# A change to a kernel

A Trainium2 kernel in Tile. Each change is traced through the code before it is run; then its result is given, and at the end why.

## The inputs

From the reference program:

~~~python
D_MODEL = 1024
BATCH = 1
SEQ = 128
DEPTH = 1
DEC_BATCH = 1
DEC_SEQ = 512
PAST_LEN = 128
GRID_W = 64
HEAD_DIM = 64
A_HEADS = 8
A_KV_HEADS = 2
B_HEADS = 8
A_WIDTH = A_HEADS * HEAD_DIM
A_KV_WIDTH = A_KV_HEADS * HEAD_DIM
B_WIDTH = B_HEADS * HEAD_DIM
D_FF = 4 * D_MODEL
WIN_H = 8
WIN_W = 16
Q_BLOCK = 128
ROPE_BASE = 10000.0
ROPE_PAIRS = HEAD_DIM // 4
RMS_EPS = 1e-6
N_MOD = 6
IN_SPLITS = (A_WIDTH, A_KV_WIDTH, A_KV_WIDTH, B_WIDTH, B_WIDTH, B_WIDTH, D_MODEL, D_MODEL)
IN_WIDTH = sum(IN_SPLITS)
SPLIT_POINTS = tuple(int(i) for i in np.cumsum(IN_SPLITS)[:-1])
NEG_INF = -1e30
kernel_name = 'hybrid_dit_gqa_natten_prefix_step'
_drawn_inputs = setup_inputs
def setup_inputs(seed: int = 0) -> dict:
    key = jax.random.key(seed)
    ks = jax.random.split(key, 24)
    nrm = jax.random.normal
    f32 = jnp.float32
    d = D_MODEL
    return {
        'x_prompt': nrm(ks[0], (BATCH, SEQ, d), f32),
        'x_sample': nrm(ks[1], (DEC_BATCH, DEC_SEQ, d), f32),
        'cache_a_k': nrm(ks[2], (DEC_BATCH, DEPTH, PAST_LEN, A_KV_HEADS, HEAD_DIM), f32),
        'cache_a_v': nrm(ks[3], (DEC_BATCH, DEPTH, PAST_LEN, A_KV_HEADS, HEAD_DIM), f32),
        'cache_b_k': nrm(ks[4], (DEC_BATCH, DEPTH, PAST_LEN, B_HEADS, HEAD_DIM), f32),
        'cache_b_v': nrm(ks[5], (DEC_BATCH, DEPTH, PAST_LEN, B_HEADS, HEAD_DIM), f32),
        'c': nrm(ks[6], (DEC_BATCH, d), f32),
        'c_ctx': nrm(ks[7], (d,), f32),
        'w_mod': nrm(ks[8], (DEPTH, d, N_MOD * d), f32) * (0.5 * d ** -0.5),
        'b_mod': nrm(ks[9], (DEPTH, N_MOD * d), f32) * 0.01,
        'norm1_g': 1.0 + 0.01 * nrm(ks[10], (DEPTH, d), f32),
        'norm2_g': 1.0 + 0.01 * nrm(ks[11], (DEPTH, d), f32),
        'w_in': nrm(ks[12], (DEPTH, d, IN_WIDTH), f32) * d ** -0.5,
        'q_norm_g': 1.0 + 0.01 * nrm(ks[13], (DEPTH, HEAD_DIM), f32),
        'k_norm_g': 1.0 + 0.01 * nrm(ks[14], (DEPTH, HEAD_DIM), f32),
        'nat_bias': nrm(ks[15], (DEPTH, B_HEADS, 2 * WIN_H - 1, 2 * WIN_W - 1), f32) * 0.1,
        'w_br_a': nrm(ks[16], (DEPTH, A_WIDTH, d), f32) * A_WIDTH ** -0.5,
        'w_br_b': nrm(ks[17], (DEPTH, B_WIDTH, d), f32) * B_WIDTH ** -0.5,
        'w_out': nrm(ks[18], (DEPTH, d, d), f32) * d ** -0.5,
        'w_mlp_in': nrm(ks[19], (DEPTH, d, D_FF), f32) * d ** -0.5,
        'w_mlp_out': nrm(ks[20], (DEPTH, D_FF, d), f32) * D_FF ** -0.5,
        'final_norm_g': 1.0 + 0.01 * nrm(ks[21], (d,), f32),
    }
def setup_inputs(seed=0):
    import zlib
    import numpy as np
    out = dict(_drawn_inputs(seed))
    spreads = {}
    factors = {'cache_a_k': 8.0,
     'cache_a_v': 8.0,
     'cache_b_k': 5.364,
     'cache_b_v': 4.339,
     'b_mod': 3.775,
     'norm1_g': 6.096,
     'norm2_g': 8.0,
     'q_norm_g': 8.0,
     'k_norm_g': 5.818,
     'nat_bias': 8.0,
     'final_norm_g': 5.519}
    for name, (base, spread) in spreads.items():
        noise = np.random.default_rng([zlib.crc32(name.encode()), seed]).standard_normal(out[name].shape)
        drawn = base * np.exp(spread * noise) if base else spread * noise
        out[name] = __import__('jax').numpy.asarray(drawn.astype(out[name].dtype))
    for name, factor in factors.items():
        out[name] = (out[name] * factor).astype(out[name].dtype)
    return out
~~~

## The kernel

This version passes the check below. Parts that the changes do not touch are left out, as marked.

~~~python
import math
from contextlib import ExitStack
import numpy as np
import concourse.bass as bass
import concourse.tile as tile
from concourse import mybir
from concourse._compat import with_exitstack
F32 = mybir.dt.float32
F32R = mybir.dt.float32r
AF = mybir.ActivationFunctionType
OP = mybir.AluOpType
AX = mybir.AxisListType
P = 128
NT = 640
HT = 320
KT = 8
EPS = 1e-6
FIRST = (4, 0, 5)
AFILL = (21, 29, 1, 10, 2, 6, 3, 14, 22)
BFILL = (30, 11, 7, 15, 12, 8, 16, 13, 9, 17)
GATES = (21, 29, 22, 30)
# ... lines 22 to 28 stand in the diff
QO = 0
QD = 0
QG = 1
# ... lines 32 to 39 stand in the diff
Q0P = 0
RL = 1
OU = 1800
MG = 2
W2P = 2
WARM = (15, 3, 2, 5, 0, 0, 3)
NMS = 9
W0P = 0
WAH = (4, 6)
NST = 3
NB = 4
NU = 6
NR = 5
BLKPOOL = (("A12", "A22"), ())
AUTO = (0, 0)
# ... lines 55 to 57 left out
LOTAIL = tuple(("S4", n) for n in range(4))
NSUM = (1, 2)
TP = 4
TQ = 2
P3 = 8
# ... lines 63 to 65 left out
HALVES = (slice(0, HT), slice(HT, NT))
@with_exitstack
def trunk_layer(ctx: ExitStack, tc: tile.TileContext, xT, small_in, wmodA, wmodB, tabs, cacheK, cacheV, bias,
                w_in, w_br, w_out, w1, w2, yT, akT, avT, bkT, bvT):
    nc = tc.nc
    PE, ACT, DVE = nc.tensor, nc.scalar, nc.vector
    MISC = nc.gpsimd
    DQ = (nc.gpsimd, nc.sync, nc.scalar)
    cst = ctx.enter_context(tc.tile_pool(name="cst", bufs=1))
    sp = ctx.enter_context(tc.tile_pool(name="sp", bufs=1))
    wp = ctx.enter_context(tc.tile_pool(name="wp", bufs=1))
    hp_ = ctx.enter_context(tc.tile_pool(name="hp", bufs=1))
    banks = ExitStack()
    ctx.callback(banks.close)
    BANKS = {"pp": {"g": 2, "s": 3, "t": 2, "o": 1}, "pa": {"S": 2, "t": 2, "o": 1, "g": 1}}
    psum = {}
    def open_banks(kind, name):
        banks.close()
        psum["p"] = banks.enter_context(tc.tile_pool(name=name, bufs=1, space=bass.MemoryType.PSUM, reuse_waits="tile"))
        psum["n"], psum["kind"] = BANKS[kind], kind
    open_banks("pp", "pp")
    phase = ExitStack()
    ctx.callback(phase.close)
    cur = {}
    def open_phase(name, nu):
        phase.close()
        cur["p"] = phase.enter_context(tc.tile_pool(name=name, bufs=1, reuse_waits="tile"))
        cur["nu"] = nu
        return cur["p"]
    def u(name, dt=F32):
        return cur["p"].tile([P, NT], dt, tag="u", bufs=cur["nu"], name=name)
    def h_pair(name):
        return tuple(hp_.tile([P, NT], F32R, tag="h", bufs=16, name=name + x) for x in "hl")
    def o_tile(name, dt=F32):
# ... lines 100 to 107 stand in the diff
        return psum["p"].tile([P, 512], F32, tag=tag, bufs=psum["n"][tag], name=name)
    def ps_g():
        return ps_("g", "pg")
    def ps_2():
        return psum["p"].tile([P, 2, 512], F32, tag="S", bufs=2, name="pss")
    def ps_s():
        return ps_("s", "pss") if "s" in psum["n"] else ps_2()[:, 0]
    def ps_t():
        return ps_("t", "pt")
    def ps_o():
        return ps_("o", "po")
    def r32(ap):
        return ap.bitcast(F32)
    ACT.preload_act_table_set("natural_log_exp_and_others")
    p0 = open_phase("p0", 9)
# ... lines 123 to 133 left out
    DVE.tensor_scalar(qg, qk_g[:, 0:1], 0.125, None, op0=OP.mult)
    MS, W0S = {}, {}
    def mod_load(f, qs=range(2)):
        for q in qs:
            st = p0.tile([P, 1024], F32, tag="ms", bufs=NMS, name="ms")
            nc.sync.dma_start(st, wmodA[f, :, q * 1024:(q + 1) * 1024])
            MS[f, q] = st
    def w0_load(q):
        for n in FIRST:
            W0S[n, q] = p0.tile([P, 256], F32, tag="ws", bufs=6, name="ws")
            nc.sync.dma_start(W0S[n, q], w_in[n][:, q * 256:(q + 1) * 256])
    xs = []
    def x_load(i):
        x = p0.tile([P, 2, NT], F32, tag="x2", bufs=4, name=f"x{i}")
        nc.sync.dma_start(x, xT[:, 2 * i:2 * i + 2, :])
        xs.extend(x[:, j] for j in range(2))
# ... lines 150 to 153 left out
    mod_load(0, (1,))
    w0_load(0)
    mod_load(1)
    sc_e = cst.tile([P, KT, 2], F32, name="sc_e")
    dr = ctx.enter_context(tc.tile_pool(name="dr", bufs=1, space=bass.MemoryType.DRAM))
    silu = dr.tile([2, KT, P], F32, name="silu")
    b1 = cst.tile([P, 48], F32, name="b1")
    DVE.tensor_scalar(b1, bm, 1.0, None, op0=OP.add)
    def sq_add(acc, x, f, sl):
        q = acc if f == 0 else u("sq")
        ACT.activation(q[:, sl], x[:, sl], AF.Square)
        if 0 < f < KT - 1:
# ... lines 166 to 172 stand in the diff
        ACT.activation(rstd[:, sl], rstd[:, sl], AF.Exp, scale=-0.5)
    def w_order():
        for n in AFILL:
            yield ("in", n), w_in[n]
        for n in BFILL:
            yield ("in", n), w_in[n]
        for n in range(KT):
            for key, src in ((("in", 18 + n), w_in[18 + n]), (("in", 26 + n), w_in[26 + n]), (("br", n), w_br[n])):
                if key[0] == "br" or key[1] not in GATES:
# ... lines 182 to 189 stand in the diff
        todo = later if todo is None else todo
        n = len(todo)
        for f in todo[:n]:
            f()
        del todo[:n]
    class Weights:
        def __init__(self):
            self.order = list(w_order())
            self.pos = {k: i for i, (k, _) in enumerate(self.order)}
            self.st, self.t = {}, {}
            self.nd = self.nc = self.live = self.busy = 0
            self.extra = False
        def feed(self):
            while self.nd < len(self.order) and self.busy < NST:
                key, src = self.order[self.nd]
                self.st[key] = st = wp.tile([P, KT, P], F32, tag="st", bufs=NST, name="wst")
                nc.sync.dma_start(st, src.rearrange("p (k n) -> p k n", k=KT))
                self.busy += 1
                self.nd += 1
        def conv(self):
            self.feed()
            key, src = self.order[self.nc]
            self.busy -= 1
            st = self.st.pop(key)
            if key in EXTRA:
                self.extra = True
                hi, lo = (dp.tile([P, KT, P], F32R, tag="w4" + x, bufs=1, name="w4") for x in "hl")
            else:
                hi, lo = (wp.tile([P, KT, P], F32R, tag="w" + x, bufs=3, name="w" + x) for x in "hl")
# ... lines 219 to 221 left out
            if key in LOSET:
                ACT.activation(lo, r32(hi), AF.Copy, scale=-1.0)
                nc.gpsimd.dma_start(lo, src.bitcast(F32R).rearrange("p (k n) -> p k n", k=KT), accum_op=OP.add)
            elif key in WPOOLSET:
                for ks in (slice(0, 4), slice(4, KT)) if key[0] == "in" else (slice(0, KT),):
                    nc.gpsimd.tensor_sub(lo[:, ks], st[:, ks], r32(hi[:, ks]))
            else:
                for ks in (slice(0, 4), slice(4, KT)) if key[0] == "in" else (slice(0, KT),):
                    DVE.tensor_sub(lo[:, ks], st[:, ks], r32(hi[:, ks]))
            self.t[self.nc] = (hi, lo)
            self.nc += 1
        def get(self, *key):
            i = self.pos[key]
            while self.nc <= i:
                self.conv()
            return self.t.pop(i)
        def done(self, *key):
            if key in EXTRA:
                self.extra = False
            else:
                self.live -= 2
            self.ahead()
        def ahead(self):
            while self.nc < len(self.order):
                key = self.order[self.nc][0]
                if key in EXTRA and self.extra:
                    return
                if key not in EXTRA and self.live + 2 > 6:
                    return
                self.conv()
# ... lines 252 to 259 stand in the diff
        wh, wl = w
        xh, xl = x[xk]
        sl = HALVES[h]
        PE.matmul(ps, wh[:, k], xh[:, sl], start=first, stop=False)
        PE.matmul(ps, wh[:, k], xl[:, sl], start=False, stop=False)
        PE.matmul(ps, wl[:, k], xh[:, sl], start=False, stop=last)
    def gemm(ps, w, x, h, ks=range(KT)):
        ks = list(ks)
        for i, k in enumerate(ks):
            gemm_k(ps, w, x, h, k, i if len(ks) < KT else k, i == 0, i == len(ks) - 1)
    def split(dst, src, sl=slice(None)):
        ACT.activation(dst[0][:, sl], src[:, sl], AF.Copy)
        DVE.tensor_sub(dst[1][:, sl], src[:, sl], r32(dst[0][:, sl]))
    SEGS = {0: ((slice(0, P), 0), (slice(P, HT), 1)), 1: ((slice(HT, NT), 1),),
            2: ((slice(0, P), 0), (slice(P, NT), 1))}
    def modulate(todo, rstd, h, between=None):
        todo = [(dst, x, s, sh, u("xm")) for dst, x, s, sh in todo]
        for dst, x, s, sh, t in todo:
            for sl, g in SEGS[h]:
                DVE.scalar_tensor_tensor(t[:, sl], x[:, sl], s[:, g:g + 1], rstd[:, sl], op0=OP.mult, op1=OP.mult)
        if between:
            between()
        for dst, x, s, sh, t in todo:
            for sl, g in SEGS[h]:
                ACT.activation(dst[0][:, sl], t[:, sl], AF.Identity, bias=sh[:, g:g + 1])
        for dst, x, s, sh, t in todo:
            for sl, g in SEGS[h]:
                DVE.scalar_tensor_tensor(dst[1][:, sl], t[:, sl], sh[:, g:g + 1], r32(dst[0][:, sl]),
                                         op0=OP.add, op1=OP.subtract)
# ... lines 289 to 293 left out
    H1, rows, ss, xm, rstd = [], {}, {}, {}, u("rstd")
    def warm(n):
        for _ in range(n):
# ... lines 297 to 320 left out
        for sl, g in SEGS[2] if f else SEG0:
# ... lines 322 to 326 left out
        for sl, g in segs or SEGS[2]:
            ACT.activation(H1[f][0][:, sl], xm[f][:, sl], AF.Identity, bias=ss[f][0][:, g:g + 1])
    def h_lo(f):
        for sl, g in SEGS[2]:
# ... lines 331 to 337 left out
    def w0_conv(q, tiles=range(3), parts="hl"):
        for i in tiles:
            ks = slice(2 * q, 2 * q + 2)
            st = W0S[FIRST[i], q].rearrange("p (k n) -> p k n", k=2)
# ... lines 342 to 349 left out
        for sl in HALVES if i == 3 else (slice(0, NT),):
# ... lines 351 to 358 left out
        ACT.activation(r, r, AF.Exp, scale=-0.5)
# ... lines 360 to 372 left out
        ACT.activation(sc_e, cc, AF.Exp, scale=-1.0)
        DVE.tensor_scalar(sc_e, sc_e, 1.0, None, op0=OP.add)
        DVE.reciprocal(sc_e, sc_e)
        DVE.tensor_mul(sc_e, sc_e, cc)
        DVE.tensor_scalar(b1, bm, 1.0, None, op0=OP.add)
# ... lines 378 to 460 left out
    def qk_squares(src, buf=None):
        sq = (buf or rf)("qsq")
        ACT.activation(sq[:, :HT], src, AF.Square)
        return sq
    def qk_scale(raw, g, h, sq, bank=ps_x, src=None, buf=None):
        sl = HALVES[h]
        src = raw[:, sl] if src is None else src
# ... lines 468 to 473 left out
    def rope(raw, eng=DVE, eng2=None, buf=None):
# ... lines 475 to 507 left out
    def v_stack(raw, cvp, bank=ps_x):
# ... lines 509 to 551 left out
    class HeadA:
# ... lines 553 to 572 left out
        def T(self, t):
# ... lines 574 to 577 left out
            def pv():
# ... lines 579 to 604 left out
    class HeadB:
# ... lines 606 to 614 left out
        def S(self, qt):
# ... lines 616 to 623 left out
            whole = self.p[0][0] if qt == 3 else u("pb")
# ... lines 625 to 632 left out
        def T(self, gi):
# ... lines 634 to 647 left out
            def pv():
# ... lines 649 to 663 left out
                while self.late and (gi == 2 or self.late[0][0] < gi):
                    _, d, w, q = self.late.pop(0)
# ... lines 666 to 674 left out
    class CtxPair:
# ... lines 676 to 679 left out
        def S(self, _):
            j = self.j
            if self.mixer == "a":
                qs, ks = AQ[j], (AK[j // 2],) * 2
            else:
                qs, ks = BQS[j], BK[j]
# ... lines 686 to 692 left out
            for e in range(2):
                ACT.activation(p[:, e * P:(e + 1) * P], ps[:, e, 0:P], AF.Exp, bias=nm[:, e:e + 1],
                               accum_out=sm[:, e:e + 1])
# ... lines 696 to 699 left out
        def T(self, _):
# ... lines 701 to 704 left out
            def pv():
# ... lines 706 to 714 left out
    AQ, BQS, BK, BV = {}, {}, {}, {}
    after = []
# ... lines 717 to 725 left out
    def fill_tile(n, F):
# ... lines 727 to 732 left out
        raw = qs = None
        for h in range(2):
# ... lines 735 to 747 left out
            else:
                if h == 0:
                    raw = kr_tile() if kind == "bk" else o_tile("raw")
# ... lines 751 to 766 left out
        if kind == "aq":
            sq = []
# ... lines 769 to 777 left out
        elif kind == "bv":
            DQ[QO].dma_start(bvT[j], raw[:, 0:P])
            BV[j], (p1, p2) = v_stack(raw, cv[:, (j + 1) * P:(j + 2) * P])
            def last():
# ... lines 782 to 832 left out
    qraw, vraw = (o_tile("raw") for _ in range(2))
# ... lines 834 to 846 left out
    AK = k_stack(k_split(kraw, NT + P), 1, NT + P, (DQ[1],) * 2)
# ... lines 848 to 862 left out
    def attention(units):
        prev = pend = None
        for cur_u in units + [None]:
# ... lines 866 to 883 left out
            steps = max(cur_u.nS if cur_u else 0, prev.nT if prev else 0)
            for i in range(steps):
# ... lines 886 to 891 left out
                if tail:
                    _, new = prev.T(i)
                if pend is not None:
                    pend()
                for f in todo:
# ... lines 897 to 901 left out
        while after:
            after.pop(0)()
    todo = []
    for j in range(4):
        todo += [HeadA(2 * j), HeadA(2 * j + 1), CtxPair("a", j)]
    for j in range(4):
        todo += [HeadB(2 * j), HeadB(2 * j + 1), CtxPair("b", j)]
    attention(todo)
    pe_order.close()
    open_phase("late", NU)
    v_pool = ExitStack()
    ctx.callback(v_pool.close)
    cur["v"] = v_pool.enter_context(tc.tile_pool(name="v", bufs=1, side="right", reuse_waits="tile"))
    mod_pool = ExitStack()
    ctx.callback(mod_pool.close)
    dp = mod_pool.enter_context(tc.tile_pool(name="mods", bufs=1, reuse_waits="tile"))
    parts = cst.tile([P, 2, 32, 2], F32, name="parts")
    mods = parts[:, 0]
    MODS = [*range(8), *(8 * i + f for f in range(KT) for i in (1, 2)), *range(24, 32)]
    def wide(ap):
# ... lines 922 to 948 stand in the diff
            elif 16 <= n < 24 and n % MG == MG - 1:
                mods_done(n - 8 - MG + 1, n - 8 + 1)
                mods_done(n - MG + 1, n + 1)
            yield
    lm = late_mods()
    lm_n = [0, 0]
    def mod_step(n=1):
        for _ in range(min(n, 64 - lm_n[0])):
            next(lm)
            lm_n[0] += 1
    def mod_pace(used, pe=3220):
        lm_n[1] = min(lm_n[1] + pe - used, 4000)
        while lm_n[1] > 0 and lm_n[0] < 64:
            mod_step()
            lm_n[1] -= MCOST
    def mod(chunk, f):
        return mods[:, 8 * chunk + f]
    def sigmoid(ps, s=None):
        s = s or u("sg")
        ACT.activation(s[:, :HT], ps, AF.Exp, scale=-1.0)
        ACT.activation(s[:, :HT], s[:, :HT], AF.Ln, bias=1.0)
        ACT.activation(s[:, :HT], s[:, :HT], AF.Exp, scale=-1.0)
# ... lines 971 to 977 left out
    manual = ExitStack()
    ctx.callback(manual.close)
    if MAN:
        manual.enter_context(tc.manual_schedule(engines={(DVE.engine, ACT.engine, PE.engine)[i] for i in MAN}))
    AOS, BOS = [], []
    for j in range(4):
        for src, dst in ((AO[j], AOS), (BO[j], BOS)):
# ... lines 985 to 987 left out
    M = []
    for n in range(KT):
# ... lines 990 to 1018 left out
        M.append(m)
    mod_step(16 - lm_n[0])
    def order(n, tail):
        a = [(i, h) for i in range(n - tail) for h in range(2)]
        return a + [(i, h) for h in range(2) for i in range(n - tail, n)]
    side = []
    def unit(w, x, h):
        ps = un.ps()
        flush_later()
        for k in range(KT):
            gemm_k(ps, w, x, h, k, k, k == 0, k == KT - 1)
            if k == 3 and side:
                side.pop(0)()
        if side:
            side.pop(0)()
        return ps
    def units(todo, x, late):
        bank = [un.ps() for _ in todo]
        for ks in (range(late), range(late, KT)):
            for ps, (w, h) in zip(bank, todo):
                for k in ks:
                    gemm_k(ps, w, x, h, k, k, k == 0, k == KT - 1)
                if side:
                    side.pop(0)()
        return bank
    def add_gated(n, ps, h, chunk):
        off = HALVES[h].start
# ... lines 1046 to 1125 stand in the diff
        return lambda k: (T[i - 1][k][:, L0], T[i - 1][k][:, L1])
# ... lines 1127 to 1133 stand in the diff
        for c in range(4):
            for o, n in FIRST1 if c else ():
                yield 1, c, n, o
            for x in FIRST2 if c else FIRST0:
                yield (1 if len(x) > 2 else 2), c, x[1], x[0]
            for o in ("S3", "A22", "S2", "S1", "S4"):
                for n in range(4):
                    yield 2, c, n, o
    SEQ = list(products())
    class Operands:
        def __init__(self):
            self.st = {}
            self.loads = []
            for l, c, n, o in SEQ:
                k = (l, c, n, "A" if o in ("A11", "A12") else "B")
                if k not in self.loads:
                    self.loads.append(k)
# ... lines 1151 to 1153 left out
        def src(self, l, c, n, e):
            return (w1[8 * c + 2 * n + e] if l == 1 else w2[c, 2 * n + e]).rearrange("p (k n) -> p k n", k=KT)
        def feed(self):
            while self.nl < len(self.loads):
                l, c, n, x = self.loads[self.nl]
                if x == "A":
                    if W.nd < len(W.order) or W.busy + self.busy["A"] >= NST:
                        return
                    t = wp.tile([P, KT, P], F32, tag="st", bufs=NST, name="wst")
# ... lines 1163 to 1197 left out
        def ahead(self):
            self.feed()
            while self.nc < len(SEQ) and W.live < 6 and (SEQ[self.nc][0], *SEQ[self.nc][1:3],
                                                         "A" if SEQ[self.nc][3] in ("A11", "A12") else "B") in self.st:
                self.conv()
        def get(self, x):
            while x not in self.t:
                self.conv()
            return self.t.pop(x)
    bp, pp8 = [], []
    def bank():
        return pp8[0].tile([P, 512], F32, tag="b", bufs=8, name="b")[:, :HT]
    class Temps:
        def __init__(self):
            self.spare = []
        def get(self):
            if not self.spare:
                t = u("tp")
                self.spare += [t[:, L0], t[:, L1]]
            return self.spare.pop(0)
    class Pair:
        pass
    tp1, tp2 = Temps(), Temps()
    pairs, HID, OPD = {}, {}, {}
    XOF = {"A11": "B11", "A12": "B21", "S3": "T3", "S2": "T2", "A22": "T4", "S1": "T1", "S4": "N22"}
    XN = {"A11": natural(0, L0), "A12": natural(4, L0), "S3": formed(3), "S2": formed(2), "A22": natural(0, L1),
          "S1": formed(1), "S4": natural(4, L1)}
    def opd(c, name):
        if (c, name) not in OPD:
            OPD[c, name] = (bp[0].tile([P, 8, HT], F32R, tag="op3", bufs=1, name="op") if len(OPD) % 3 == 2 else
                            m.tile([P, 8, HT], F32R, tag="op", bufs=2, name="op"))
        return OPD[c, name]
    def hid_raw(c, b):
        if (c, b) not in HID:
            HID[c, b] = m.tile([P, 4, HT], F32, tag=f"hid{b}", bufs=1, name=f"hid{b}")
        return HID[c, b]
    def operand(c, name, ks=slice(0, 4)):
        t, src = opd(c, name), hid_raw(c, {"B11": 11, "B21": 21, "T4": 21, "N22": 22}.get(name, 12))[:, ks]
        hi, lo = t[:, ks], t[:, 4 + ks.start:4 + ks.stop]
        if name == "N22":
            ACT.activation(hi, src, AF.Copy, scale=-1.0)
            DVE.scalar_tensor_tensor(lo, src, -1.0, r32(hi), op0=OP.mult, op1=OP.subtract)
        else:
            ACT.activation(hi, src, AF.Copy)
            DVE.tensor_sub(lo, src, r32(hi))
    def t_raw(c, name, ks=slice(0, 4)):
        b11, b12, b21, b22 = (hid_raw(c, b)[:, ks] for b in (11, 12, 21, 22))
        if name == "T3":
            DVE.tensor_sub(b12, b22, b12)
        elif name == "T2":
            DVE.tensor_add(b12, b12, b11)
        elif name == "T4":
            DVE.tensor_sub(b21, b21, b12)
        else:
            DVE.tensor_sub(b12, b22, b12)
    def relu2r(dst, src):
        ACT.activation(dst, src, AF.Relu)
# ... lines 1255 to 1261 stand in the diff
        if o in ("A11", "S3") and hasattr(p, "bA11") and hasattr(p, "bS3"):
# ... lines 1263 to 1269 stand in the diff
            DVE.tensor_sub(p.w, b, p.w)
            relu2r(hid_raw(c, 22)[:, n], p.w)
        if o == "S4":
            DVE.tensor_sub(p.pv, p.pv, b)
            relu2r(hid_raw(c, 12)[:, n], p.pv)
    def gate_half(i, src, h, g=None):
        g = (mods if g is None else g)[:, 24 + i]
        off = HALVES[h].start
        for sl, j in SEGS[h]:
            DVE.scalar_tensor_tensor(X1[i][:, sl], src[:, sl.start - off:sl.stop - off], g[:, j:j + 1],
                                     X1[i][:, sl], op0=OP.mult, op1=OP.add)
    nrm = {0: [], 1: []}
    direct = {0: [], 1: []}
    def done_half(i, h):
        x, first_, last_ = X1[i][:, HALVES[h]], not nrm[h], len(nrm[h]) == KT - 1
        if first_:
            nrm[h].append(tt_tile("acc3"))
        else:
            nrm[h].append(None)
        acc = r32(nrm[h][0][:, L0])
        q = acc if first_ else r32(tt_tile("sq3")[:, L0])
        ACT.activation(q, x, AF.Square)
        if len(nrm[h]) > KT - NSUM[h]:
            direct[h].append(q)
        elif not first_:
            (nc.gpsimd if SQP else DVE).tensor_add(acc, acc, q)
        ACT.activation(x, x, AF.Copy, scale=gn[:, 2, i:i + 1])
        if last_:
            rs = r32(tt_tile("rstd3")[:, L0])
            def norm():
                b = bank()
                for k, a in enumerate([acc] + direct[h]):
                    PE.matmul(b, ones, a, start=k == 0, stop=k == NSUM[h])
                if POW:
                    DVE.tensor_scalar(rs, b, EPS, -0.5, op0=OP.add, op1=OP.pow)
                else:
                    ACT.activation(rs, b, AF.Ln, bias=eps)
                    ACT.activation(rs, rs, AF.Exp, scale=-0.5)
            def final(f):
                y = X1[f][:, HALVES[h]]
                (DVE if h or f not in FINP else nc.gpsimd).tensor_mul(y, y, rs)
                (nc.sync, nc.scalar)[f % 2].dma_start(yT[:, f, HALVES[h]], y)
            side.extend([lambda: None] * (0 if h else LAG3) + [norm] + [lambda f=f: final(f) for f in range(KT)])
    WS = [None] * 4
    def fold(n):
        for h in range(2):
            gate_half(2 * n + 1, WS[n], h, neg)
    def layer2(c, n, o, b, p):
        if c < 3:
            if o == "A11":
                WS[n] = tp1.get()
                ACT.activation(WS[n], b, AF.Copy)
                gate_half(2 * n, WS[n] if GPV else b, 1)
# ... lines 1323 to 1328 stand in the diff
        if o == "A11":
            p.pv = tp1.get()
            ACT.activation(p.pv, b, AF.Copy)
            gate_half(2 * n, b, 1)
        if o == "A12":
            gate_half(2 * n, b, 0)
            done_half(2 * n, 0)
        if o == "S3":
            DVE.tensor_add(p.pv, p.pv, b)
        if o == "A22":
            p.x = tp2.get()
            DVE.tensor_sub(p.x, b, p.pv)
            gate_half(2 * n + 1, p.pv, 1, neg)
        if o == "S2":
            DVE.tensor_add(p.x, p.x, b)
            gate_half(2 * n + 1, p.x, 0)
            done_half(2 * n + 1, 0)
        if o == "S1":
            gate_half(2 * n + 1, b, 1)
            done_half(2 * n + 1, 1)
        if o == "S4":
# ... lines 1350 to 1425 stand in the diff
            if (o, n) == ("A11", 3):
                operand(c, "T4")
            if (o, n) == ("A12", 3):
                operand(c, "T2")
                t_raw(c, "T1")
            if (o, n) == ("S3", 3):
                operand(c, "T1")
            if (o, n) == ("S2", 3):
                operand(c, "N22")
        OPS[0].ahead()
# ... lines 1436 to 1441 stand in the diff
    K = w.shape[0]
    w = w[:, n0:n1].reshape(K // P, P, (n1 - n0) // P, P)
    return np.ascontiguousarray(w.transpose(2, 1, 0, 3)).reshape((n1 - n0) // P, P, K)
def _rope_tables():
    t = np.arange(512)
    col, row = t // 8, t % 8
    inv = (10000.0 ** (-np.arange(16, dtype=np.float64) / 16))
    ang = np.zeros((P, 512))
    sgn = np.zeros((P, 1))
    for p in range(P):
        d = p % 64
        ang[p] = (row if d < 32 else col) * inv[d % 16]
# ... lines 1454 to 1468 left out
def _host(i):
# ... lines 1470 to 1494 left out
    bias = nb[:, _bias_index()]
# ... lines 1496 to 1498 left out
    arrays = dict(
        xT=feat(x), small_in=small, wmodA=wmodA, wmodB=wmodB, tabs=_rope_tables(), cacheK=cacheK, cacheV=cacheV, bias=bias,
        w_in=_tiles(a["w_in"][0], 0, 4352), w_br=wbr, w_out=_tiles(a["w_out"][0], 0, 1024),
        w1=_tiles(a["w_mlp_in"][0], 0, 4096), w2=np.stack([_tiles(w2[c], 0, 1024) for c in range(4)]),
# ... lines 1503 to 1524 left out
~~~

## The check

Each version is built for the chip and then run in the instruction-level simulator with its race detector on. The run must end, and the outputs must be finite and agree with the reference within bounds. A version can fail by a data race, a semaphore race, a deadlock, NaN or inf, wrong values, a read of memory that it has not written, or a refusal by the build. The simulator fills memory that was never written with NaN and refuses most reads of bytes that still belong to an earlier tile. Tile gives a tile its slot at its first write; tiles of one tag take their slots in the order in which the code first writes them, while other ready work may be reordered; a deadlock over slots is found when the kernel is built.

## Change 1, to the kernel above

~~~diff
--- before.py
+++ after.py
@@ -22,7 +22,6 @@
 STEP = {"pa": 2100, "pp": 2500}
 UNIT = 440
 WPO = 4
-WP1 = 0
 KPOOL = 0
 QPOOL = 1
 QB = 1
@@ -32,8 +31,8 @@
 QM = 1
 LASTO = (0, 2, 1)
 NG = 2
-MCOST = 1500
-LAG = (0, 4)
+MCOST = 1300
+LAG2 = 2
 MAN = (0,)
 NSMALL = 348
 QP = 2
@@ -100,8 +99,14 @@
         return hp_.tile([P, NT], dt, tag="o", bufs=9, name=name)
     def v_tile(name):
         return cur["v"].tile([P, NT], F32R, tag="v", bufs=16, name=name)
+    ttp = []
+    def tt_pair(name):
+        return cur["p"].tile([P, 2 * NT], F32R, tag="tt", bufs=6, name=name)
     def tt_tile(name):
-        return cur["p"].tile([P, NT], F32R, tag="tt", bufs=12, name=name)
+        if not ttp:
+            t = tt_pair(name)
+            ttp.extend((t[:, :NT], t[:, NT:]))
+        return ttp.pop(0)
     def small(name, n=2, bufs=24):
         return sp.tile([P, n], F32, tag=f"s{n}", bufs=bufs, name=name)
     def ps_(tag, name):
@@ -166,7 +171,7 @@
             DVE.tensor_add(acc[:, sl], acc[:, sl], q[:, sl])
         return q
     def rstd_half(acc, last, rstd, sl):
-        p, n = ps_t(), sl.stop - sl.start
+        p, n = bank() if pp8 else ps_t(), sl.stop - sl.start
         PE.matmul(p[:, :n], ones, acc[:, sl], start=True, stop=False)
         PE.matmul(p[:, :n], ones, last[:, sl], start=False, stop=True)
         ACT.activation(rstd[:, sl], p[:, :n], AF.Ln, bias=eps)
@@ -182,8 +187,6 @@
                     yield key, src
         for n in range(KT):
             yield ("out", n), w_out[n]
-        for n in range(KT):
-            yield ("w1", n), w1[n]
     later = []
     posts = []
     def flush_later(todo=None):
@@ -252,8 +255,8 @@
             if OPS:
                 OPS[0].ahead()
     OPS = []
-    WPOOLSET = {("out", n) for n in range(WPO, KT)} | {("w1", n) for n in range(WP1)}
-    EXTRA = {("out", 4), ("w1", 0)}
+    WPOOLSET = {("out", n) for n in range(WPO, KT)}
+    EXTRA = {("out", 4)}
     LOSET = {(x, n) for x, a, b in LOACC for n in range(a, b) if x != "in" or n not in GATES[2:]}
     W = Weights()
     def gemm_k(ps, w, x, h, k, xk, first, last):
@@ -922,27 +925,22 @@
         return ap.unsqueeze(2).broadcast_to([P, ap.shape[1], 2])
     def mods_done(n0, n1):
         m = mods[:, n0:n1]
-        DVE.tensor_add(m, parts[:, 0, n0:n1], parts[:, 1, n0:n1])
         if 16 <= n0 < 24:
             DVE.tensor_add(m, m, wide(b1[:, 16 + n0:16 + n1]))
             DVE.tensor_mul(m, m, wide(gn[:, 1, n0 - 16:n1 - 16]))
         else:
             DVE.tensor_add(m, m, wide(bm[:, 16 + n0:16 + n1]))
     def late_mods():
-        cb = [tt_tile("cb") for _ in range(4)]
+        cb = [r32(tt_pair("cb")[:, :1024]) for _ in range(2)]
         for i in range(2):
-            for q in range(2):
-                MISC.dma_start(r32(cb[2 * q + i][:, :512]),
-                               silu[i, 4 * q:4 * q + 4].rearrange("k p -> (k p)").partition_broadcast(P))
+            MISC.dma_start(cb[i], silu[i].rearrange("k p -> (k p)").partition_broadcast(P))
         for n in MODS:
             st = dp.tile([P, 1024], F32, tag="ms", bufs=3, name="wmt")
             DQ[QM].dma_start(st, wmodB[n])
-            for q in range(2):
-                for i in range(2):
-                    t = dp.tile([P, 512], F32, tag="mt", bufs=2, name="mt")
-                    DVE.scalar_tensor_tensor(t, st[:, q * 512:(q + 1) * 512], 1.0, r32(cb[2 * q + i][:, :512]), op0=OP.mult,
-                                             op1=OP.mult, accum_out=parts[:, q, n, i:i + 1])
-                if q == 0:
+            for i in range(2):
+                t = dp.tile([P, 1024], F32, tag="mt", bufs=1, name="mt")
+                DVE.scalar_tensor_tensor(t, st, 1.0, cb[i], op0=OP.mult, op1=OP.mult, accum_out=mods[:, n, i:i + 1])
+                if i == 0:
                     yield
             if n in (7, 31):
                 mods_done(n - 7, n + 1)
@@ -1046,80 +1044,66 @@
         for sl, g in SEGS[h]:
             DVE.scalar_tensor_tensor(X1[n][:, sl], ps[:, sl.start - off:sl.stop - off], mod(chunk, n)[:, g:g + 1],
                                      X1[n][:, sl], op0=OP.mult, op1=OP.add)
-    def norm_pieces(acc, last, rstd, h, apply):
-        return [lambda: None] * LAG[h] + [lambda: rstd_half(acc, last, rstd, HALVES[h])] + [lambda f=f: apply(range(f, min(f + NG, KT)))
-                                                     for f in range(0, KT, NG)]
-    def norm2(fs, h):
-        mod_step(16 + 4 * (fs.stop + -fs.stop % MG) - lm_n[0])
-        modulate([(H2[f], X1[f], mod(2, f), mod(1, f)) for f in fs], rstd2, h)
-    X1 = {}
-    acc2, rstd2 = u("acc2"), u("rstd2")
-    H2 = [h_pair(f"hh{f}") for f in range(KT)]
-    Wt = {}
-    for n, h in order(KT, 4):
-        if n not in Wt:
-            Wt[n] = W.get("out", n)
-            X1[n] = o_tile(f"x1_{n}")
-            nc.sync.dma_start(X1[n], xT[:, n, :])
-        ps = unit(Wt[n], M, h)
-        if h:
-            W.done("out", n)
-        add_gated(n, ps, h, 0)
-        sq = sq_add(acc2, X1[n], n, HALVES[h])
-        if n < KT - 4 or h == 0 and n < KT - 1:
-            mod_pace(OU)
-        elif n == KT - 1:
-            side += norm_pieces(acc2, sq, rstd2, h, lambda fs, h=h: norm2(fs, h))
-    def final(fs, sl):
-        for f in fs:
-            DVE.tensor_mul(X1[f][:, sl], X1[f][:, sl], rstd3[:, sl])
-            (nc.sync, nc.scalar)[f % 2].dma_start(yT[:, f, sl], X1[f][:, sl])
-    def relu2(dst, src, h):
-        r, sl = u("rl"), HALVES[h]
-        ACT.activation(r[:, :HT], src, AF.Relu)
-        if RL:
-            ACT.activation(r[:, :HT], r[:, :HT], AF.Square)
-            ACT.activation(dst[0][:, sl], r[:, :HT], AF.Copy)
-        else:
-            ACT.activation(dst[0][:, sl], r[:, :HT], AF.Square)
-        def rest():
-            if not RL:
-                DVE.tensor_mul(r[:, :HT], r[:, :HT], r[:, :HT])
-            DVE.tensor_sub(dst[1][:, sl], r[:, :HT], r32(dst[0][:, sl]))
-        flush_later(posts)
-        posts.append(rest)
     T = [{}, {}, {}]
     L0, L1 = slice(0, HT), slice(HT, NT)
-    def t_pieces(k):
-        raw = {}
-        def cut(dst, src, sl0, sl1):
-            ACT.activation(dst[0][:, sl0], src, AF.Copy)
-            later.append(lambda: DVE.tensor_sub(dst[1][:, sl1], src, r32(dst[0][:, sl0])))
-        def p0():
-            if k == 2:
-                mod_step(64 - lm_n[0])
-            for i in range(3):
-                T[i][k] = tt_tile(f"t{i + 1}_{k}")
-            for i in range(2):
-                raw[i] = u("hr")
-                DVE.tensor_add(raw[i], r32(H2[k + 4 * i][0]), r32(H2[k + 4 * i][1]))
-            raw[2] = u("t12")
-            DVE.tensor_sub(raw[2][:, L0], raw[0][:, L1], raw[0][:, L0])
-            cut((T[0][k], T[0][k]), raw[2][:, L0], L0, L1)
-        def p1():
-            DVE.tensor_sub(raw[2][:, L1], raw[1][:, L1], raw[2][:, L0])
-            cut((T[1][k], T[1][k]), raw[2][:, L1], L0, L1)
-        def p2():
-            DVE.tensor_sub(raw[0][:, L0], raw[1][:, L1], raw[0][:, L1])
-            cut((T[2][k], T[2][k]), raw[0][:, L0], L0, L1)
-        def p2b():
-            t4[k] = tp2.get()
-            DVE.tensor_sub(t4[k], raw[1][:, L0], raw[2][:, L1])
-        def p3():
-            cut(H2[k], t4[k], L1, L1)
-            for t in H2[k + 4]:
-                ACT.activation(t[:, L1], r32(t[:, L1]), AF.Copy, scale=-1.0)
-        return [p0, p1, p2, p2b, p3]
+    RAW0, RAW1 = {}, []
+    def rstd2_half(last, h):
+        return lambda: rstd_half(acc2, last, rstd2, HALVES[h])
+    def scaled(t, f, h):
+        off = HALVES[h].start
+        for sl, g in SEGS[h]:
+            d = t[:, sl.start - off:sl.stop - off]
+            DVE.scalar_tensor_tensor(d, X1[f][:, sl], mod(2, f)[:, g:g + 1], rstd2[:, sl], op0=OP.mult, op1=OP.mult)
+    def shifted(t, f, h):
+        off = HALVES[h].start
+        for sl, g in SEGS[h]:
+            d = t[:, sl.start - off:sl.stop - off]
+            ACT.activation(d, d, AF.Identity, bias=mod(1, f)[:, g:g + 1])
+    def norm_first(f0):
+        mod_step(16 + 4 * (f0 + 2) - lm_n[0])
+        todo = []
+        for f in range(f0, f0 + 2):
+            if f < 4:
+                RAW0[f] = r32(tt_tile("raw"))
+            t = RAW0[f % 4][:, HALVES[f // 4]]
+            scaled(t, f, 0)
+            todo.append((f, t))
+        for f, t in todo:
+            shifted(t, f, 0)
+            cut(H2[f][0][:, L0], H2[f][1][:, L0], t)
+    def norm_last(k):
+        for f in (k, k + 4):
+            scaled(RAW1[0][:, f], f, 1)
+            shifted(RAW1[0][:, f], f, 1)
+    def t_new(i, k):
+        T[i][k] = tt_tile(f"t{i + 1}_{k}")
+        return tp2.get()
+    def cut(hi, lo, src):
+        ACT.activation(hi, src, AF.Copy)
+        later.append(lambda: DVE.tensor_sub(lo, src, r32(hi)))
+    def cut_t(i, k, src):
+        cut(T[i][k][:, L0], T[i][k][:, L1], src)
+    def t3_piece(k):
+        r = t_new(2, k)
+        DVE.tensor_sub(r, RAW1[0][:, k + 4], RAW1[0][:, k])
+        cut_t(2, k, r)
+    def t2_piece(k):
+        b11, b21, b12, b22 = RAW0[k][:, L0], RAW0[k][:, L1], RAW1[0][:, k], RAW1[0][:, k + 4]
+        r = t_new(1, k)
+        DVE.tensor_sub(b12, b12, b11)
+        DVE.tensor_sub(r, b22, b12)
+        DVE.tensor_sub(b21, b21, r)
+        cut_t(1, k, r)
+    def t4_piece(k):
+        cut(H2[k][0][:, L1], H2[k][1][:, L1], RAW0[k][:, L1])
+    def t1_piece(k):
+        T[0][k] = tt_tile(f"t1_{k}")
+        cut_t(0, k, RAW1[0][:, k])
+    def n22_piece(k):
+        f, b22 = k + 4, RAW1[0][:, k + 4]
+        hi, lo = (t[:, L1] for t in H2[f])
+        ACT.activation(hi, b22, AF.Copy, scale=-1.0)
+        later.append(lambda: DVE.scalar_tensor_tensor(lo, b22, -1.0, r32(hi), op0=OP.mult, op1=OP.subtract))
     def natural(k0, sl):
         return lambda k: (H2[k0 + k][0][:, sl], H2[k0 + k][1][:, sl])
     def formed(i):
@@ -1127,7 +1111,11 @@
     FIRST1 = [("A11", 0), ("A22", 0), ("S3", 0), ("S3", 1), ("A22", 1), ("A12", 0), ("A11", 1), ("S2", 0), ("A12", 1),
               ("S1", 0), ("S2", 1), ("S3", 2), ("S4", 0), ("A22", 2), ("S1", 1), ("A11", 2), ("S4", 1), ("A12", 2),
               ("S2", 2), ("S3", 3), ("S1", 2), ("A22", 3), ("A11", 3), ("S4", 2), ("A12", 3), ("S2", 3)]
-    FIRST0 = [("A11", 0), ("A11", 1), ("A11", 2), ("A12", 0), ("A12", 1), ("A11", 3), ("A12", 2), ("A12", 3)]
+    FIRST0 = [("A11", 0, 1), ("A11", 1, 1), ("A11", 2, 1), ("A12", 0, 1), ("A12", 1, 1), ("A11", 3, 1), ("A12", 2, 1),
+              ("A12", 3, 1), ("S3", 0, 1), ("S3", 1, 1), ("S3", 2, 1), ("S3", 3, 1), ("A11", 0), ("A11", 1), ("A11", 2),
+              ("S2", 0, 1), ("S2", 1, 1), ("S2", 2, 1), ("A22", 0, 1), ("S2", 3, 1), ("A22", 1, 1), ("A22", 2, 1),
+              ("A22", 3, 1), ("S1", 0, 1), ("S1", 1, 1), ("S4", 0, 1), ("S1", 2, 1), ("S4", 1, 1), ("S1", 3, 1),
+              ("S4", 2, 1), ("S4", 3, 1), ("A12", 0), ("A11", 3), ("A12", 1), ("A12", 2), ("A12", 3)]
     FIRST2 = [("A11", 0), ("S1", 3, 1), ("A11", 1), ("S4", 3, 1), ("A12", 0), ("A12", 1),
               ("A11", 2), ("A11", 3), ("A12", 2), ("A12", 3)]
     def products():
@@ -1255,7 +1243,10 @@
         ACT.activation(dst, dst, AF.Square)
     def layer1(c, n, o, b, p):
         if o == "A11":
-            p.pv, p.w, p.x = tp1.get(), tp1.get(), tp2.get()
+            if c:
+                p.pv, p.w, p.x = tp1.get(), tp1.get(), tp2.get()
+            else:
+                p.pv, p.w, p.x = (hid_raw(0, i)[:, n] for i in (12, 22, 21))
             ACT.activation(p.pv, b, AF.Copy)
         if o == "A12":
             relu2r(hid_raw(c, 11)[:, n], b)
@@ -1263,7 +1254,9 @@
             DVE.tensor_add(p.w, p.pv, p.bS3)
             if hasattr(p, "bA22"):
                 DVE.tensor_sub(p.x, p.bA22, p.w)
-        if o == "S2":
+        if o == "S2" and not hasattr(p, "bA22"):
+            DVE.tensor_sub(p.x, b, p.w)
+        elif o == "S2" or o == "A22" and hasattr(p, "bS2"):
             DVE.tensor_add(p.x, p.x, b)
             relu2r(hid_raw(c, 21)[:, n], p.x)
         if o == "S1":
@@ -1323,6 +1316,8 @@
             elif o == "S3":
                 DVE.tensor_add(WS[n], WS[n], b)
             else:
+                if c == 0 and o == "A12":
+                    DVE.tensor_add(b, b, WS[n])
                 e, h = {"A12": (0, 0), "A22": (1, 0), "S2": (1, 0), "S1": (1, 1), "S4": (0, 1)}[o]
                 gate_half(2 * n + e, b, h, neg if o == "S4" else None)
             return
@@ -1350,76 +1345,65 @@
             gate_half(2 * n, b, 1, neg)
             done_half(2 * n, 1)
     OPS.append(Operands())
-    v_pool.close()
-    m = ctx.enter_context(tc.tile_pool(name="ops", bufs=1, side="right", reuse_waits="tile"))
     neg = parts[:, 1]
     def pairs_pool():
         mod_pool.close()
         bp.append(ctx.enter_context(tc.tile_pool(name="pairs", bufs=1, reuse_waits="tile")))
         DVE.tensor_scalar(neg[:, 24:32], mods[:, 24:32], -1.0, None, op0=OP.mult)
         OPS[0].feed()
-    t4 = {}
-    side += [q for k in range(4) for p in t_pieces(k)[:TP] for q in (p, lambda: None)[:TQ]]
+    X1 = {}
+    acc2, rstd2 = u("acc2"), u("rstd2")
+    H2 = [h_pair(f"hh{f}") for f in range(KT)]
     Wt = {}
-    for n in range(3):
-        Wt[n] = W.get("w1", n)
-    first = units([(Wt[n], 0) for n in range(3)], H2, 6)
-    todo = [(i, h) for h in range(2) for i in range(4)] + [(4, 0), (4, 1), (5, 0), (5, 1), (6, 0), (7, 0), (6, 1), (7, 1)]
-    for n, h in todo:
-        if (n, h) == AUTO:
-            manual.close()
+    for n, h in order(KT, 4):
         if n not in Wt:
-            Wt[n] = W.get("w1", n)
-        ps = first.pop(0) if first else unit(Wt[n], H2, h)
+            Wt[n] = W.get("out", n)
+            X1[n] = o_tile(f"x1_{n}")
+            nc.sync.dma_start(X1[n], xT[:, n, :])
+        ps = unit(Wt[n], M, h)
         if h:
-            W.done("w1", n)
-        e, i = n % 2, n // 2
-        relu2r(hid_raw(0, ((11, 12), (21, 22))[e][h])[:, i], ps)
-        mod_pace(1600)
-        if (n, h) == (3, 1):
+            W.done("out", n)
+        add_gated(n, ps, h, 0)
+        sq = sq_add(acc2, X1[n], n, HALVES[h])
+        if n < KT - 4 or h == 0 and n < KT - 1:
+            mod_pace(OU)
+        elif n == KT - 1 and h == 0:
+            side += [rstd2_half(sq, 0)] + [lambda f=f: norm_first(f) for f in range(0, KT, 2)]
+        if (n, h) == (5, 1):
             mod_step(64 - lm_n[0])
             pairs_pool()
-        if i > 1:
-            ks = slice(0, 3) if i == 2 else slice(3, 4)
-            if h == 0:
-                operand(0, ("B11", "B21")[e], ks)
-            elif e:
-                t_raw(0, "T3", ks)
-    while side:
-        side.pop(0)()
-    flush_later()
+    v_pool.close()
+    m = ctx.enter_context(tc.tile_pool(name="ops", bufs=1, side="right", reuse_waits="tile"))
     manual.close()
     banks.close()
     pp8.append(ctx.enter_context(tc.tile_pool(name="pp8", bufs=1, space=bass.MemoryType.PSUM, reuse_waits="tile")))
-    side += [lambda: None] * P3 + [p for k in range(4) for p in t_pieces(k)[TP:] + [lambda: None]]
-    OPS[0].ahead()
-    for x in SEQ:
-        l, c, n, o = x
-        w = OPS[0].get(x)
-        if l == 1:
-            xk = XN[o]
-        else:
-            s = opd(c, XOF[o])
-            xk = lambda k, s=s: (s[:, k], s[:, 4 + k])
-        p = pairs.setdefault((l, c, n), Pair())
-        whole = {"A12": "A11", "S1": "S2", "S4": "S2"}.get(o)
-        b = getattr(p, "b" + whole) if whole else bank()
-        setattr(p, "b" + o, b)
+    RAW1.append(r32(opd(0, "raw")))
+    def steps(*fs):
+        return [lambda fs=fs: [f(k) for f, k in fs]]
+    side += [lambda: None] * LAG2 + [rstd2_half(sq, 1)]
+    side += steps((norm_last, 0)) + steps((norm_last, 1), (t3_piece, 0)) + steps((norm_last, 2), (t3_piece, 1))
+    side += steps((norm_last, 3), (t3_piece, 2)) + steps((t3_piece, 3))
+    for f in (t2_piece, t4_piece, t1_piece, n22_piece):
         for k in range(4):
+            side += steps((f, k))
+    def product(b, w, xk, o, whole, ks=range(4)):
+        for k in ks:
             xh, xl = xk(k)
             PE.matmul(b, w[:, k], xh, start=not whole and k == 0, stop=False, skip_group_check=True)
             PE.matmul(b, w[:, k], xl, start=False, stop=False, skip_group_check=True)
             PE.matmul(b, w[:, 4 + k], xh, start=False, stop=o not in ("A11", "S2", "S1") and k == 3, skip_group_check=True)
+    def evict(l, c, n, o, b, p):
         (layer1 if l == 1 else layer2)(c, n, o, b, p)
         W.live -= 1
-        if l == 1 and o in ("A12", "S2") and n > 1:
-            operand(c, "B11" if o == "A12" else "B21", slice(0, 3) if n == 2 else slice(3, 4))
-        if l == 1 and o == "S2":
-            fold(n)
-        if l == 1 and o == "S4" and n > 1:
-            t_raw(c, "T3", slice(0, 3) if n == 2 else slice(3, 4))
-        if l == 2:
-            if (o, n) == ("A11", 2):
+        if l == 1:
+            if o in ("A12", "S2" if c else "A22") and n > 1:
+                operand(c, "B11" if o == "A12" else "B21", slice(0, 3) if n == 2 else slice(3, 4))
+            if o == "S2" and c:
+                fold(n)
+            if o == "S4" and n > 1:
+                t_raw(c, "T3", slice(0, 3) if n == 2 else slice(3, 4))
+        else:
+            if (o, n) == (("A11", 2) if c else ("A12", 0)):
                 operand(c, "T3")
                 t_raw(c, "T2")
                 t_raw(c, "T4")
@@ -1436,6 +1420,34 @@
         flush_later()
         if side:
             side.pop(0)()
+    OPS[0].ahead()
+    todo = list(SEQ)
+    while todo:
+        group = [todo.pop(0)]
+        while todo and group[0][:2] == todo[0][:2] == (1, 0) and group[0][3] == todo[0][3] == "S3":
+            group.append(todo.pop(0))
+        jobs = []
+        for x in group:
+            l, c, n, o = x
+            w = OPS[0].get(x)
+            if l == 1:
+                xk = XN[o]
+            else:
+                t = opd(c, XOF[o])
+                xk = lambda k, t=t: (t[:, k], t[:, 4 + k])
+            p = pairs.setdefault((l, c, n), Pair())
+            whole = {"A12": "A11", "S1": "S2", "S4": "S2"}.get(o)
+            if (l, c, o) == (2, 0, "A12"):
+                whole = None
+            b = getattr(p, "b" + whole) if whole else bank()
+            setattr(p, "b" + o, b)
+            jobs.append((b, w, xk, o, whole, (l, c, n, o, b, p)))
+        if len(jobs) > 1:
+            for b, w, xk, o, whole, _ in jobs:
+                product(b, w, xk, o, whole, range(2))
+        for b, w, xk, o, whole, e in jobs:
+            product(b, w, xk, o, whole, range(2 if len(jobs) > 1 else 0, 4))
+            evict(*e)
     while side:
         side.pop(0)()
 def _tiles(w, n0, n1):
~~~

### Trace

1. The diff in order.
 - Constants: `WP1` goes, `MCOST` falls to 1300, `LAG` becomes `LAG2 = 2`.
 - `tt`: 12 slots of `[P, NT]` become 6 of `[P, 2 * NT]`, handed out as halves through `ttp`.
 - `rstd_half` takes `bank()` once `pp8` exists.
 - `w1` leaves `w_order`, `WPOOLSET` and `EXTRA`.
 - `late_mods`: full-width `cb`, `mt` of 1024 with one buffer, sums straight into `mods`.
 - `norm_pieces`, `norm2`, `relu2` and `t_pieces` go. `RAW0`, `RAW1`, `norm_first`, `norm_last`, `cut` and the piece functions arrive.
 - `FIRST0` gains 28 layer-1 products of chunk 0.
 - `layer1`: for c = 0, pv/w/x live in `hid`, and S2 may precede A22.
 - `layer2`: c = 0 A12 adds `WS[n]`.
 - The `out` gemm moves below `OPS.append`. The main loop is split into `product`/`evict`, with S3 products grouped.

2. `tt` space: 12 * 640 * 4 = 30720 bytes before, 6 * 1280 * 4 = 30720 now, so there is no growth. `mt` is 2 * 512 against 1 * 1024 fp32, also equal.

3. `late_mods`. Each tile n makes two sums into `mods[:, n, i:i+1]` and yields twice, so 32 tiles give 64 yields. Does `norm_first(0)` find its modulation? It asks for 16 + 8 = 24 yields, which is 12 tiles: 0..7, then 8, 16, 9, 17. At n = 17 `n % MG == MG - 1`, and `mods_done` covers 8..9 and 16..17 before that yield. For f0 = 6 it asks for 48, covering 15 and 23. `neg` is `parts[:, 1]`, now written only by the `tensor_scalar` in `pairs_pool`, after `mod_step(64 - lm_n[0])`. Sound.

4. First side list. After (7,0) five items are queued. Units (4,1), (5,1), (6,1), (7,1) pop two each, so the fifth runs inside (6,1). `norm_first` reads only X1's first half, which is complete for all f. Its last `later` entries are flushed at the start of unit (7,1). H2's L0 halves are therefore whole before A11 and A12.

5. Algebra of the new pieces. RAW0[k] holds b11 in L0 and b21 in L1; RAW1 holds b12 at k and b22 at k+4. T3 = b22 - b12. T2 = b22 - (b12 - b11), T4 = b21 - T2, T1 = b12 - b11, and N22 = -b22. `formed(3)` is `T[2]`, which `t_new(2, k)` fills, and the others match in the same way. Nothing wrong there.

6. `layer1` for c = 0, n = 0: A11 copies to hid12. S3 gives w = pv + S3 in hid22. S2 comes first, so x = S2 - w. A22 adds and squares, and the operand for B21 is formed at A22 2 and 3. S1 rewrites w only afterwards. For c > 0, `FIRST1` has A22 before S2 for every n, so the old branch is taken. Values agree.

7. Chunk-0 layer 2. A12 has its own bank with `start` at k = 0 (`whole = None`). `DVE.tensor_add(b, b, WS[n])` has one PSUM input and one SBUF input, with an fp32 result. The Trainium skill's PSUM page allows one PSUM tensor input and 4-byte writes. WS[n] is still A11 alone, since the layer-2 S3 products follow.

8. Operand slots. Creation order: raw in op, B11 in op, B21 in op3, T3 in raw's slot, T4 in B11's, T2 in B21's. T3 is created at (A12, 0), position 32, and raw's last reader is a side item at position 24, flushed at 25. T4 comes at (A11, 3), after that product, and T2 at (A12, 3). No slot cycle appears.

9. `tt` slots: cb takes two pairs, RAW0 two, T3 two, T2 two (cb's), T1 two (RAW0's). `t1_piece(0)` comes after a flush has emitted `t4_piece(3)`'s last read of RAW0. No cycle there either. Whether left-out lines leave an odd half in `ttp` cannot be seen.

10. Main side list against products. The items are:
 - 1, 2: empty (`LAG2 = 2`)
 - 3: `rstd2_half(sq, 1)`
 - 4: norm_last 0
 - 5: norm_last 1, t3_piece 0
 - 6: norm_last 2, t3_piece 1
 - 7: norm_last 3, t3_piece 2
 - 8: t3_piece 3
 - 9-12: t2; 13-16: t4; 17-20: t1; 21-24: n22

 Nothing is left over from step 4, so evict j pops item j.

11. Products: positions 1-8 are A11 0, 1, 2, A12 0, 1, A11 3, A12 2, 3. Positions 9-12 are S3 0..3. Is all of T3 written when S3 starts? `evict` ends with `flush_later()` and then `side.pop(0)()`. `cut` issues the ACT copy of hi at once, but puts the lo subtraction into `later`. Thus:
 - evict 6 pops t3_1, and its lo is emitted in evict 7.
 - evict 7 pops t3_2, and its lo is emitted in evict 8.
 - evict 8 flushes first, then pops t3_3. Its hi is written and its lo stays in `later`.

12. Then the group of four S3 forms. The first loop runs `product(..., range(2))`, k = 0 and 1, both complete. The second loop's first job runs `product(b, w, xk, o, whole, range(2, 4))`, and only after it `evict(*e)`, which holds the next flush. At k = 3 `xl` is `T[2][3][:, L1]`, read by `PE.matmul(b, w[:, k], xl, ...)`. The only writer of those columns is `DVE.tensor_sub(lo, src, r32(hi))`, still pending. The read is traced before its writer, so Tile orders the write after the read. Those 320 columns hold nothing of this tile.

13. Does something flush in between? `bank()`, `opd`, `setattr` and `product` do not. `unit` does, but is not called here. `OPS[0].get` may call `conv`, whose body is left out. The printed `Weights.conv` lines hold no flush, and the `ahead` in evict 8 comes before the pop. No printed line closes the question.

14. Is the same true for the other operands? t2_3 is popped at 12 and flushed at 13, and S2 0 is position 16. t4_3: 16, flushed 17, used at 19. t1_3: 20, flushed 21, used at 24. n22_3: 24, flushed 25, used at 26. Only S3 is one product short.

15. Weighing. The schedule, slots and algebra hold elsewhere. The S3 0 product, on every schedule, reads the lo half of T3's k = 3 before any instruction has written it. That is expected as a refused or uninitialised read; NaN in the output would be only its consequence. The remaining doubt is a flush in the unseen `Operands.conv`.

Verdict before the run: it reads memory that it has not written, or goes out of bounds (chance of passing: 17 in 100).

### Result

The version read memory that it had not written, or went out of bounds.

~~~text
RuntimeError: Attempt to read data for sbuf tensor t3_2_6386 (id: 979) accessed memory that's potentially conflicting with
  - osh_3975 (line 104, id: 683)
~~~

## Trying a fix

Step 12 found it. `t3_2` in the message is likely the pair whose second half is `T[2][3]`: `tt_pair` names a pair after its first half. `osh` is an earlier tile on those bytes. The pending subtraction must be emitted before the group's k = 3; a flush between its loops suffices.

~~~diff
--- before.py
+++ after.py
@@ -1446,4 +1446,5 @@
             for b, w, xk, o, whole, _ in jobs:
                 product(b, w, xk, o, whole, range(2))
+            flush_later()
         for b, w, xk, o, whole, e in jobs:
             product(b, w, xk, o, whole, range(2 if len(jobs) > 1 else 0, 4))
~~~

The flush emits the lo half of `T[2][3]` after the products at k = 0 and 1 and before those at k = 2 and 3, so Tile makes the matmul wait for it. Its source and hi half were emitted in evict 8. No tile, slot or side position changes, and the subtraction waits for no S3 product, so no new deadlock is likely. The remaining risk is a wrong value or a read that the first error hid. Chance of passing: 85 in 100.

The patched version passed the check.

The run confirms the cause and the place: with the flush between the group's two loops, the check passes. The patch cures the fault, because the write of the low half is now traced before its reader. Nothing of the change is given up: the grouping stays, and the k = 0 and 1 products still come ahead of the subtraction. The patched version was not run on a chip. No other printed place needs the same mend.

## Why change 1 failed

Tile orders accesses as the code traces them: a write emitted after a read waits for that read and cannot feed it. The order in which the Python code runs therefore decides the case, as the trace found.

Before the change, the `w1` units ran most of the pieces that formed T1, T2 and T3, `while side:` ran those still queued, and the `flush_later()` after it emitted the low halves still pending before the main loop began. The change moved those pieces into the main loop and dropped that drain. The grouping is not needed for the fault: S3 0 alone would also read k = 3 before the flush in its own `evict`.

A chip would multiply by stale bytes and likely give wrong values; this follows from the code, not from a run.

The trace in hindsight. The verdict before the run was right, and by the true cause. Steps 11 and 12 decided it. Recounting `FIRST0` gives S3 at positions 9 to 12, S2 0 at 16, S1 0 at 24, S4 0 at 26 and layer-2 A12 0 at 32, all as the trace has them.

Step 13 left open the `conv` of `Operands`, which is left out; the result shows that nothing there flushed in time. Step 9 left open whether an odd half remained in `ttp`; the tile's name fits an even split, with k = 2 first in its pair. Line 104 in the message is the `tile` call in `tt_pair`, so `osh` is an earlier `tt` pair made by left-out lines; the list in step 9 lacks it. The patched version passed with slots and side positions unchanged, so no second fault was hidden from the check.

To carry over. When the write of part of an operand waits in a queue, find the last flush before each read of that part, and check that it runs after the piece that queues the write.
